# A change to a kernel

A Trainium2 kernel in raw Bass. Each change is traced through the code before it is run; then its result is given, and at the end why.

## The inputs

From the reference program:

~~~python
D_MODEL = 1024
BATCH = 1
SEQ = 256
DEPTH = 1
CTX_LEN = 256
GRID_W = 64
POOL_WINDOWS = (2, 4, 8, 16)
POOL_GROUPS = len(POOL_WINDOWS)
POOL_GROUP_DIM = 128
POOL_WIDTH = POOL_GROUPS * POOL_GROUP_DIM
GLA_HEADS = 4
GLA_DK = D_MODEL // 2
GLA_DV = D_MODEL
GLA_HK = GLA_DK // GLA_HEADS
GLA_HV = GLA_DV // GLA_HEADS
GLA_GATE_RANK = 16
GLA_GATE_NORMALIZER = 16.0
GLA_CHUNK = 64
N_BRANCHES = 2
IN_WIDTHS = (POOL_WIDTH, GLA_DK, GLA_DK, GLA_DV, GLA_DV, N_BRANCHES * D_MODEL, 2 * GLA_GATE_RANK)
IN_SPLITS = tuple(int(s) for s in np.cumsum(IN_WIDTHS)[:-1])
D_IN = int(sum(IN_WIDTHS))
N_GROUPS = 4
EXPERTS_PER_GROUP = 8
N_EXPERTS = N_GROUPS * EXPERTS_PER_GROUP
TOP_K_IN_GROUP = 2
D_EXPERT = D_MODEL // 2
MOD_CHUNKS = 6
EPS = 1e-6
DEPTH_2 = 2
CHUNK = 64
RMS_EPS = 1e-6
DN_WIDTH = D_MODEL // 2
DN_DHEAD = 128
DN_HEADS = DN_WIDTH // DN_DHEAD
DN_CONV = 4
SA_WIDTH = D_MODEL // 4
SA_DHEAD = 64
SA_HEADS = SA_WIDTH // SA_DHEAD
SA_DKV = SA_DHEAD
IDX_HEADS = 4
def setup_inputs(seed=0):
    out = dict(first_inputs(seed))
    for name, value in second_inputs(seed + 1).items():
        if name != "x":
            out[name + "_2"] = value
    return out
def setup_inputs(seed=0):
    import zlib
    import numpy as np
    out = dict(_drawn_inputs(seed))
    spreads = {}
    factors = {'router_grp_b': 8.0,
     'router_exp_b': 4.342,
     'hg_lb_2': 8.0,
     'hg_norm_2': 10.397,
     'gla_onorm_g': 2.914,
     'dn_norm_2': 5.892,
     'g_ffn_post_2': 3.044}
    for name, (base, spread) in spreads.items():
        noise = np.random.default_rng([zlib.crc32(name.encode()), seed]).standard_normal(out[name].shape)
        drawn = base * np.exp(spread * noise) if base else spread * noise
        out[name] = jnp.asarray(drawn.astype(out[name].dtype))
    for name, factor in factors.items():
        out[name] = (out[name] * factor).astype(out[name].dtype)
    return out
~~~

## The kernel

This version passes the check below. Parts that the changes do not touch are left out, as marked.

~~~python
from contextlib import ExitStack
import numpy as np
import concourse.bass as bass
from concourse import mybir
ALU = mybir.AluOpType
ACT = mybir.ActivationFunctionType
F32 = mybir.dt.float32
I32 = mybir.dt.int32
AX = mybir.AxisListType
P = 128
D = 1024
T = 256
KT = D // P
TT = T // P
# ... lines 15 to 31 left out
SLOTS = 64
FEW = 32
FIXED, LARGE = 8, 8
VISITS, GATHERS = 16, 12
PAIRS = N_EXP // 2
# ... lines 37 to 107 left out
    offs, arrs, at = {}, [], 0
# ... lines 109 to 126 left out
    at = 0
# ... lines 128 to 132 left out
def build(nc, W, out):
    offs, _ = constants()
    ctx = ExitStack()
    with ctx:
# ... lines 137 to 157 left out
        xT = sb("xT", [P, KT, T])
# ... lines 159 to 172 left out
        PS = ctx.enter_context(nc.psum_tensor("PS", [P, 8, 512], F32))
# ... lines 174 to 184 left out
        ml = [sem(f"expert_in{i}") for i in range(6)]
        w1_read, w3_read, y_full = sem("w1_read"), sem("w3_read"), sem("y_full")
# ... lines 187 to 192 left out
        def S(name):
            return sem(name)
# ... lines 195 to 197 left out
            def bank(self, pe, key):
                b = self.banks[len(self.at) % len(self.banks)]
                if bank_uses[b]:
                    pe.wait_ge(psum_free[b], bank_uses[b])
                bank_uses[b] += 1
                units_done[0] += 1
                self.at[(self.layer, key)] = (units_done[0], b, bank_uses[b])
                return b
# ... lines 206 to 221 left out
        ph1, ph2, ph3 = Phase(range(1, 8)), Phase(range(4, 8)), Phase([4, 5, 6, 7, 0, 1, 2, 3])
        def th(t):
            return slice(t * P, (t + 1) * P)
# ... lines 225 to 362 left out
        ytok = A2.take(D)
        PT = A2.take(T)
        hid_few = hid.rearrange("p f s -> p (f s)")[:, 0:4 * SLOTS].rearrange("p (f s) -> p f s", f=4)
# ... lines 366 to 404 left out
        sc3 = A3.take(KT, T)
# ... lines 406 to 506 left out
        g2b = A3.view[:, 15360:15360 + KT * P].rearrange("p (k c) -> p k c", k=KT)
# ... lines 508 to 518 left out
        at = 0
# ... lines 520 to 559 left out
        MOD_SLABS = ((0, 1), (2, 3), (4, 5), (6, 7))
        for n, after in enumerate((("u", 0), ("gate", 0), ("gate", 1), ("gate", 3))):
            ks = MOD_SLABS[n]
# ... lines 563 to 591 left out
        LATE_BASE = loaded1[1] + 32 * (T // FEW)
# ... lines 593 to 621 left out
        def _(pe):
# ... lines 623 to 651 left out
            def modulation(h, ns):
                for n in ns:
                    src, arrived, count = first_place(h, n)
                    pe.wait_ge(arrived, count)
                    for k in range(2):
                        for j in range(4):
                            last = mm(PS[32 * j:32 * (j + 1), 0, T * h:T * (h + 1)], csil[:, 2 * n + k, :],
                                      src[:, k, j // 2, (j % 2) * T:(j % 2 + 1) * T],
                                      start=(n == 0 and k == 0), stop=(n == FIRST_PIECES - 1 and k == 1),
                                      skip_group_check=True)
# ... lines 662 to 859 left out
            for h in range(GH):
                for n, group in enumerate(KV_UNITS):
# ... lines 862 to 876 left out
                for t in range(TT):
                    place = slice(t * 256, (t + 1) * 256)
                    mm(PS[:, b, place], scT[:, h, t, :], vtok[:, 2 + t, h * 256:(h + 1) * 256], start=(t == 0),
                       stop=False, skip_group_check=True)
                    for d in range(2):
                        for c in (2 * t, 2 * t + 1):
# ... lines 883 to 885 left out
                            last = mm(PS[r, b, place], qd[:, d, h, c * CH:(c + 1) * CH], st, start=False,
                                      stop=(c == NCH - 1 and d == 1), skip_group_check=True)
# ... lines 888 to 914 left out
            def out_steps(step):
                for j in range(2):
# ... lines 917 to 921 left out
                    elif step == "two":
# ... lines 923 to 944 left out
                    for i in range(2):
                        for k in range(4):
                            last = mm(PS[:, ph1.place((bank, "wo", j)), th(i)], w4[:, k, th(i)], b4[:, k, :],
                                      start=(step in ("one", "two", "five") and i == 0 and k == 0),
                                      stop=(step in ("two", "four", "three") and i == 1 and k == 3), skip_group_check=True)
# ... lines 950 to 984 left out
            def clear(banks):
                for z in banks:
                    mm(PS[:, z, :], ytok[:, 0:P], ytok[:, 0:512], start=True, stop=True)
# ... lines 988 to 992 left out
            mm(PS[:, b, 0:32], C("before"), m32[0][:, 0], start=True, stop=False, skip_group_check=True)
            for o in (32, 64):
                mm(PS[:, b, o:o + 32], C("ones"), m32[0][:, 0], start=False, stop=False, skip_group_check=True)
            clear(range(2, 3))
            pe.wait_ge(S("routing"), 2)
            mm(PS[:, b, 64:96], C("ones"), m32[0][:, 1], start=False, stop=False, skip_group_check=True)
            mm(PS[:, b, 32:64], C("before"), m32[0][:, 1], start=False, stop=True, skip_group_check=True).then_inc(psum_full, 1)
            clear(range(3, 4))
            rounds = pe.alloc_register("rounds")
# ... lines 1002 to 1009 left out
            def scatter(f):
                return mm(PS[:, f // 2, (f % 2) * T:(f % 2 + 1) * T], ytok[:, f * P:(f + 1) * P], PT,
                          start=False, stop=False, skip_group_check=True)
            def expert_slab(s, k):
                return ring[:, s, :].rearrange("p (k n) -> p k n", k=k)
            def weight_rows(e, j, k, spare):
# ... lines 1016 to 1019 left out
                return expert_slab(2 * j + e, KT)[:, k, :]
# ... lines 1021 to 1026 left out
            def visit(i, m, spare, first=False):
# ... lines 1028 to 1030 left out
                for j in range(2):
                    for e in range(2):
                        if j and e and spare:
                            pe.wait_ge(lent_in, i * 8 * len(fourth_parts) + LENT_BASE)
                        elif j and e:
                            pe.wait_ge(ml[3], i * 8 + 8)
                        elif j and spare:
                            pe.wait_ge(wm[2], i * 8 + SPARE_W3_BASE)
                        elif j:
                            pe.wait_ge(ml[2], i * 8 + 8)
                        elif spare:
                            pe.wait_ge(wm[e], i * 8 + SPARE_BASE[e])
                        else:
                            pe.wait_ge(ml[e], i * 8 + 8)
# ... lines 1045 to 1054 left out
                    last.then_inc(w3_read if j else w1_read, 1)
                if not first:
                    pe.wait_ge(S("y_lo"), i - 1)
                    pe.wait_ge(S("y_hi"), i - 1)
# ... lines 1059 to 1064 left out
                if not first:
                    for f in range(KT):
                        last = scatter(f)
# ... lines 1068 to 1071 left out
                for e in range(2):
                    pe.wait_ge(ml[4 + e], i * 16)
                if spare:
                    pe.wait_ge(early_half, loaded1[2] + 64)
                for n, f in [(n, f) for f in range(4) for n in range(2)] if first else [(n, f) for n in range(2) for f in range(4)]:
                    for e in range(2):
                        last = mm(PS[e * SLOTS:(e + 1) * SLOTS, 6 + n, :], hid[:, f, e * SLOTS:(e + 1) * SLOTS],
                                  expert_slab(4 + e, 4)[:, f, n * 512:(n + 1) * 512], start=(f == 0), stop=(f == 3))
                    if first and f == 1 and n:
                        last.then_inc(half_read, 1)
                    if f == 3:
                        last.then_inc(y_full if n else S("y_half"), 1)
            def small_visit(i, m, h, more=True, late=None):
                few = lambda g, e: slice(g * SLOTS + e * FEW, g * SLOTS + (e + 1) * FEW)
# ... lines 1086 to 1088 left out
                for j in range(2):
                    for e in range(2):
                        if j and e and h:
                            pe.wait_ge(lent_in, i * 8 * len(fourth_parts) + LENT_BASE)
                        elif j and e:
                            pe.wait_ge(ml[3], i * 8 + 8)
                        elif j and h:
                            pe.wait_ge(wm[2], i * 8 + SPARE_W3_BASE)
                        elif j:
                            pe.wait_ge(ml[2], i * 8 + 8)
                        elif h:
                            pe.wait_ge(wm[e], i * 8 + SPARE_BASE[e])
                        else:
                            pe.wait_ge(ml[e], i * 8 + 8)
                        if j and h == 0 and e == 0:
                            pe.wait_ge(S("pt_ready"), m - 1)
                        for k in range(KT):
                            for g in range(2):
                                last = mm(PS[few(g, e), 4 + j, 0:256], hg[:, k, few(h, e)],
                                          weight_rows(e, j, k, h)[:, g * 256:(g + 1) * 256],
                                          start=(k == 0), stop=(k == KT - 1))
                    last.then_inc(w3_read if j else w1_read, 1)
                pe.wait_ge(S("y_lo"), i - 1)
                pe.wait_ge(S("y_hi"), i - 1)
                if h == 0:
                    for f in range(KT // 2):
                        scatter(f)
                elif more:
# ... lines 1117 to 1124 left out
                if h == 0:
                    for f in range(KT // 2, KT):
                        last = scatter(f)
                    last.then_inc(S("scattered"), 1)
                else:
                    weights_turn(m)
                pe.wait_ge(S("hid_ready"), i)
# ... lines 1132 to 1149 stand in the diff
                    ph2.freed(pe, ("h2t", 1, g))
                gather(m0)
                for key in (("route", 1), "rank"):
                    ph2.freed(pe, key)
                pe.wait_ge(S("rounds_ready"), 1)
                pe.reg_load(rounds, rounds_i[0:1, 0:1])
                visit(i0, m0, False, first=True)
                with pe.Fori(0, 3) as p:
                    visit(pe.snap(r * VISITS + p * 2 + 2), pe.snap(r * GATHERS + p * 2 + 2), True)
                    visit(pe.snap(r * VISITS + p * 2 + 3), pe.snap(r * GATHERS + p * 2 + 3), False)
                visit(pe.snap(r * VISITS + 8), pe.snap(r * GATHERS + 8), True)
                with pe.Fori(0, 3) as q:
                    m = pe.snap(r * GATHERS + q + 9)
                    small_visit(pe.snap(r * VISITS + q * 2 + 9), m, 0)
                    small_visit(pe.snap(r * VISITS + q * 2 + 10), m, 1)
                m9 = pe.snap(r * GATHERS + GATHERS)
                small_visit(pe.snap(r * VISITS + 15), m9, 0)
                i9 = pe.snap(r * VISITS + 16)
                pe.wait_ge(S("rounds_ready"), 2)
                late = pe.value_load(late_halves[0:1, 0:1], min_val=LATE_BASE + 64 - 32 * (T // FEW), max_val=LATE_BASE + 32)
# ... lines 1170 to 1192 stand in the diff
                pe.wait_ge(ll[i % 3], total3[i % 3] * ph3.layer + loads3[i])
                return ring[:, i % 3, 0:k * n].rearrange("p (k n) -> p k n", k=k)
            def by_feature(w, key, c0, ntile, rhs, K=KT):
                for g in range(0, ntile, 2):
                    tiles(ph3, (key, g // 2), [(half(i), lambda k, f=g + i: w[:, k, c0 + f * P:c0 + (f + 1) * P], rhs)
# ... lines 1198 to 1203 left out
            def turn(key, parts):
                b = ph3.bank(pe, key)
                for i, v in enumerate(parts):
                    last = nc.tensor.transpose(PS[:, b, i * P:(i + 1) * P], v, C("ident"))
                last.then_inc(psum_full, 1)
            for l in range(LAYERS):
# ... lines 1210 to 1229 left out
                def key_part(b, t):
                    for k in range(KT):
                        last = mm(PS[:, b, th(t)], w[:, k, BK0 - BQ0:TOK0], ready[t](k), start=(k == 0), stop=(k == KT - 1))
                    if t:
                        last.then_inc(psum_full, 1)
# ... lines 1235 to 1240 stand in the diff
                query_part(b_bq, w, 0, range(1))
                if l:
                    tail_sums[0]()
                query_part(b_bq, w, 0, range(1, 2))
                w_qi = slab3("bi", n=T)
# ... lines 1246 to 1263 left out
                for t in range(TT):
                    pairs_by_rows("is", qi, kii, t)
# ... lines 1266 to 1271 left out
                def mix_step(unit, step):
# ... lines 1273 to 1279 left out
                    elif step == "two":
                        w4, b4 = raw(0, 1), rows(1, 0)
                    elif step == "five":
# ... lines 1283 to 1285 left out
                    elif step == "six":
# ... lines 1287 to 1290 left out
                    elif step == "seven":
                        pe.wait_ge(S("held_copied"), mix_held(unit, "six"))
                        w4, b4 = mix_sums[unit][0], mix_rows[2]
                    elif step == "three":
# ... lines 1295 to 1300 left out
                    for i in range(2):
                        for k in range(4):
                            last = mm(PS[:, ph3.place((bank, unit)), th(i)], w4[:, k, th(i)], b4[:, k, :],
                                      start=(step in ("one", "two", "five") and i == 0 and k == 0),
                                      stop=(step in ("two", "three", "four") and i == 1 and k == 3), skip_group_check=True)
# ... lines 1306 to 1319 left out
                for i, m in enumerate(("incl", "blk")):
# ... lines 1321 to 1336 left out
                for g in range(4):
                    pe.wait_ge(S("qkv_steps"), due("qkv_steps", g // 2 + 1))
                    tiles(ph3, ("l2", g), [(half(i), lambda k: C("ones"), lambda k, f=2 * g + i: sc3[:, f, :])
# ... lines 1340 to 1435 left out
                for n in range(NCH):
# ... lines 1437 to 1463 left out
                    elif n == 1:
# ... lines 1465 to 1469 left out
                for par, ns in ((0, (0, 2)), (1, (1,))):
                    tiles(ph3, ("hS", par), [
# ... lines 1472 to 1474 left out
                        for j, n in enumerate(ns) for i in range(2)], 1)
# ... lines 1476 to 1478 left out
                for i in range(DNH):
                    for n in range(NCH):
                        o, r_ = (TT * i + n // 2) * CH, chunk(n % 2)
                        mm(PS[:, b_oa[n % 2], o:o + CH], u[r_, n // 2, i, :], QK[r_, i, n // 2, :],
                           start=(i == 0 and n < 2), stop=False, skip_group_check=True)
                for i in range(DNH):
                    for n in range(1, NCH):
                        o = (TT * i + n // 2) * CH
                        last = mm(PS[:, b_oa[n % 2], o:o + CH], Sd[n - 1][:, i, :], eG[:, i, n * CH:(n + 1) * CH],
                                  start=False, stop=(i == DNH - 1 and n >= NCH - 2), skip_group_check=True)
# ... lines 1489 to 1494 left out
                def attended(j, tiles_):
                    w = slab3("out", j)
                    for i in tiles_:
                        for k in (4, 5):
                            mm(PS[:, b_out[j], th(i)], w[:, k, th(i)], cat[:, k, th(0)], start=(i == 0 and k == 4), stop=False,
                               skip_group_check=True)
# ... lines 1501 to 1503 left out
                for g in range(2):
                    for i in range(2):
                        last = mm(PS[:, b_oam[g], half(i)], C("ones"), sc3[:, 2 * g + i, :], start=True, stop=True)
# ... lines 1507 to 1509 left out
                for i in range(2):
                    for n in range(1, NCH):
                        o = (i * TT + n // 2) * CH
                        mm(PS[:, b_oc[n % 2], o:o + CH], Sh[:, n - 1, i, :], eB[:, i, n * CH:(n + 1) * CH],
                           start=(i == 0 and n <= 2), stop=False, skip_group_check=True)
# ... lines 1515 to 1618 left out
                for j in range(FIRST_SUMMED, FFT // 2):
# ... lines 1620 to 1627 left out
                    if j == 3 and l + 1 == LAYERS:
                        pe.wait_ge(S("x_new"), due("x_new", 4))
                        for g in range(2):
                            turn(("xt", g), [xT[:, 4 * g + k, th(1)] for k in range(4)])
# ... lines 1632 to 1640 left out
                def down_product(name, s):
# ... lines 1642 to 1647 left out
                    elif name == "four":
                        w4, b4 = down_quarter(s, 1, 1), down_tokens(s, 4)
                    elif name == "three":
# ... lines 1651 to 1655 left out
                    for i in range(4):
                        for k in range(2):
                            last = mm(PS[:, b, th(i)], w4[:, k, th(i)], b4[:, k, :], start=(s == 0 and i == 0 and k == 0),
                                      stop=(s == DOWN_SUMMED - 1 and i == 3 and k == 1), skip_group_check=True)
                    last.then_inc(S("sum_products"), 1)
                for name, s in order[[n for n, _ in enumerate(order) if order[n] == ("one", "d0")][0]:]:
# ... lines 1662 to 1675 left out
                def out_turned(t, g, b):
                    pe.wait_ge(S("x_new"), due("x_new", 5 + 2 * t + g))
                    for k in range(4):
                        last = nc.tensor.transpose(PS[:, b, th(k)], xT[:, 4 * g + k, th(t)], C("ident"))
# ... lines 1680 to 1698 left out
            def scaled_turned(ks):
                pe.wait_ge(S("f_scaled"), ks[-1] // 2 + 1)
                for k in ks:
                    last = nc.tensor.transpose(PS[:, b_ft[k // 4], th(k % 4)], fT[:, k, th(1)], C("ident"))
                return last
            def token_sums(ks):
                pe.wait_ge(S("sq_f"), due("sq_f", 9 + ks[-1] // 2))
                for k in ks:
# ... lines 1707 to 1714 left out
        def _(sp):
            early = offs["one"][0] + 1
            sp.dma_start(cst[:, 0:early], W["consts"][:, 0:early]).then_inc(consts_in, 16)
            for s, name in enumerate(("ctx", "x")):
# ... lines 1719 to 1726 left out
            def key_half(h):
                ks = slice(KT // 2 * h, KT // 2 * (h + 1))
                sp.dma_start(slot(0)[:, ks], SL1[0][2][:, ks]).then_inc(wl[0] if h else first_keys_in, 16)
# ... lines 1730 to 1732 left out
            for n in range(FIRST_PIECES):
                if n == 2:
                    ph1.read(sp, ("xT", 3))
# ... lines 1736 to 1738 left out
            for i, (name, j, src) in enumerate(SL1[1:], 1):
                if i < 3:
                    sp.wait_ge(S("mod_read"), 2 * i)
                else:
# ... lines 1743 to 1754 left out
                    elif SL1[i - 3][0:2] in SEVEN:
                        sp.wait_ge(S("sum_products"), seven_products(SL1[i - 3][0:2], 7))
                        sp.wait_ge(S("weights_summed"), seven_sums(SL1[i - 3][0:2], 4))
                    elif SL1[i - 3][0] == "mod":
# ... lines 1759 to 1772 left out
            def fetch(s, src, k):
                sp.dma_start(ring[:, s, :].rearrange("p (k n) -> p k n", k=k), src).then_inc(ml[s], 16)
# ... lines 1775 to 1811 left out
            rounds = sp.value_load(rounds_i[0:1, 0:1], min_val=1, max_val=T // FEW)
            visits = sp.snap(rounds * PAIRS)
# ... lines 1814 to 1818 left out
            def refill(v, spare, now, following):
                sp.wait_ge(w1_read, v)
# ... lines 1821 to 1825 left out
                sp.wait_ge(w3_read, v)
                second_matrices_to_come(spare, following)
                sp.wait_ge(y_full, v)
# ... lines 1829 to 1837 left out
            def first_refill(now, following):
# ... lines 1839 to 1841 left out
                sp.wait_ge(w1_read, 1)
                for e in range(2):
                    fetch_half(e, source("moe_w1", following[e]), 1, ml[e])
                sp.wait_ge(w3_read, 1)
# ... lines 1846 to 1849 left out
                sp.wait_ge(y_full, 1)
                for e in range(2):
                    fetch_half(4 + e, source("moe_w2", now[e]), 1, ml[4 + e])
            def late_refill(v, n, now, following):
# ... lines 1854 to 1858 left out
                sp.wait_ge(w3_read, v)
# ... lines 1860 to 1862 left out
                sp.wait_ge(y_full, v)
                if n == 2:
                    for part in range(2):
                        for e in range(2):
                            fetch_half(4 + e, source("moe_w2", now[e]), part, late_half if part else ml[4 + e])
# ... lines 1868 to 1874 left out
            sp.sem_inc(late_half, 32 * (T // FEW))
# ... lines 1876 to 1878 left out
            with sp.Fori(1, sp.snap(rounds * (PAIRS // 2) - 2)) as q:
                for n in range(2):
                    v = sp.snap(q * 2 + 1 + n)
                    refill(v, n == 1, expert_pair(v), expert_pair(sp.snap(q * 2 + 2 + n)))
            sp.wait_ge(S("rounds_ready"), 2)
            lv = sp.value_load(late_visit[0:1, 0:1], min_val=PAIRS - 3, max_val=T // FEW * PAIRS - 3)
            for n in range(3):
                v = sp.snap(lv + n)
                late_refill(v, n, expert_pair(v), expert_pair(sp.snap(lv + n + 1)) if n < 2 else None)
# ... lines 1888 to 1897 stand in the diff
                        if before in last_unit3:
                            ph3.read(sp, last_unit3[before])
                        elif SL3[before][0] in MIXED:
                            sp.wait_ge(S("sum_products"), mix_at(SL3[before][0], MIX_ORDER[SL3[before][0]][6]))
                        elif SL3[before][0] == "up":
# ... lines 1903 to 1905 left out
                        elif SL3[before][1] < DOWN_SUMMED:
# ... lines 1907 to 1912 left out
                    for q, (wn, r0, r1, c0, c1, o) in enumerate(parts):
# ... lines 1914 to 1928 left out
        def _(act):
# ... lines 1930 to 1939 left out
            for n, (dst, src) in enumerate(PARAMS[0:N_FIRST]):
# ... lines 1941 to 1945 left out
            act.sem_inc(S("silu_c"), 1)
            log_exp_table()
            act.wait_ge(x_in, 32)
            A(xn[:, 0, 0, :], xraw[:, 0, 0, :], ACT.Square, accum_out=token_rstd[:, 0:1])
            A(xn[:, 1, 0, :], xraw[:, 1, 0, :], ACT.Square, accum_out=token_rstd[:, 2:3]).then_inc(S("squares"), 1)
# ... lines 1951 to 1977 left out
            for n, (bank, at, tile, j) in enumerate((("vA", 1, 0, 0), ("vD", 5, 2, 1), ("vA", 7, 0, 1))):
# ... lines 1979 to 2045 left out
            for h in range(GH):
# ... lines 2047 to 2050 left out
                A(osq[h], by_tile, ACT.Square).then_inc(psum_free[b], 1)
# ... lines 2052 to 2055 left out
            def seven_copies(key):
                n = SEVEN.index(key)
                for m, (bank, product, dst) in enumerate((("A", 1, seven_place(key, 0, 0)), ("A", 3, seven_place(key, 0, 1)),
# ... lines 2059 to 2078 left out
            def squares_of_x1(t):
                for j in range(2):
                    act.wait_ge(S("x1_new"), 2 * t + j + 1)
                    A(h2n[:, 4 * j:4 * j + 4, th(t)], xT[:, 4 * j:4 * j + 4, th(t)], ACT.Square).then_inc(S("sq2"), 1)
# ... lines 2083 to 2104 left out
            rounds = act.alloc_register("rounds")
            def gathered_low(i):
                act.wait_ge(S("gathered"), act.snap(i * 2 - 1))
                A(hg[:, 0:4, :], PS[:, 6, :].rearrange("p (k s) -> p k s", k=4), ACT.Copy).then_inc(S("hg_lo"), 1)
            def visit(i, m):
                act.wait_ge(w1_read, i)
# ... lines 2111 to 2114 left out
                act.wait_ge(S("y_half"), i)
                A(ytok[:, 0:512], PS[:, 6, :], ACT.Copy).then_inc(S("y_lo"), 1)
            def small_visit(i, m, h, more=True):
                rows = slice(h * SLOTS, (h + 1) * SLOTS)
                act.wait_ge(w1_read, i)
# ... lines 2120 to 2123 left out
                A(hid_few.rearrange("p f s -> p (f s)"), PS[:, 4, 0:256], ACT.Copy).then_inc(S("hid_ready"), 1)
                act.wait_ge(S("y_half"), i)
                A(ytok[rows, 0:512], PS[rows, 6, :], ACT.Copy).then_inc(S("y_lo"), 1)
            with act.Fori(0, rounds) as r:
                gathered_low(act.snap(r * GATHERS + 1))
                act.wait_ge(S("rounds_ready"), 1)
                act.reg_load(rounds, rounds_i[0:1, 0:1])
                with act.Fori(0, 8) as p:
                    visit(act.snap(r * VISITS + p + 1), act.snap(r * GATHERS + p + 1))
                with act.Fori(0, 3) as q:
                    m = act.snap(r * GATHERS + q + 9)
                    small_visit(act.snap(r * VISITS + q * 2 + 9), m, 0)
                    small_visit(act.snap(r * VISITS + q * 2 + 10), m, 1)
                m9 = act.snap(r * GATHERS + GATHERS)
# ... lines 2138 to 2153 stand in the diff
                ph3.layer = l
                def rs3(view, n, key, width=T):
                    b = ph3.read(act, key)
                    return rsqrt_mean(view, n, PS[:, b, 0:width], b, lambda e: ph3.freed(e, key))
                def rs3_all(view, parts):
                    for i, (n, key) in enumerate(parts):
# ... lines 2160 to 2182 left out
                for t in range(TT):
                    for par in range(2):
                        if t:
                            act.wait_ge(S("relu_used"), due("relu_used", par + 1))
                        evac(("is", t, par), relu[:, par], ACT.Relu)
# ... lines 2188 to 2204 left out
                for q_ in range(2):
# ... lines 2206 to 2208 left out
                    A(sc3[:, four, :], cs[:, four, :], ACT.Square).then_inc(S("qkv_steps"), 1)
# ... lines 2210 to 2281 left out
                A(sc3[:, 0:4, :], cat[:, 0:4, :], ACT.Square).then_inc(S("mixer_squares"), 1)
# ... lines 2283 to 2286 left out
                A(sc3[:, 6:8, :], cat[:, 6:8, :], ACT.Square).then_inc(S("mixer_squares"), 1)
                rs3(fT[:, 4:6, :].rearrange("p k t -> p (k t)"), 64, "ocm", 512).then_inc(S("oam_ready"), 1)
                def squares_of(key, t, parts):
                    b = ph3.read(act, key)
                    A(fsq[:, parts, th(t)], PS[:, b, :].rearrange("p (k c) -> p k c", c=P), ACT.Square)\
                        .then_inc(S("sq_f"), 1)
                def squares_of_down(g, t):
                    act.wait_ge(S("first_copied"), due("first_copied", 4 * t + g + 1))
                    A(fsq[:, 2 * g:2 * g + 2, th(t)], fT[:, 2 * g:2 * g + 2, th(t)], ACT.Square).then_inc(S("sq_f"), 1)
                def squares_of_x(n, t):
                    for i in range(2):
                        act.wait_ge(S("x_new"), due("x_new", n + i))
                        A(sc3[:, 4 * i:4 * i + 4, th(t)], xT[:, 4 * i:4 * i + 4, th(t)], ACT.Square)\
# ... lines 2300 to 2375 left out
                for g in range(4):
                    if g == 3 and l + 1 == LAYERS:
# ... lines 2378 to 2380 left out
                        act.sem_inc(S("out_copied"), 1)
# ... lines 2382 to 2390 left out
        def _(dve):
# ... lines 2392 to 2400 left out
            def x_copied(kps):
                for kp in kps:
                    b = ph1.read(dve, ("xT", kp))
                    V.tensor_copy(xT[:, 2 * kp:2 * kp + 2, :], PS[:, b, :].rearrange("p (k t) -> p k t", k=2))\
# ... lines 2405 to 2610 left out
            for h in range(GH):
# ... lines 2612 to 2632 left out
                elif h == 1:
# ... lines 2634 to 2685 left out
            dve.sem_inc(S("og_ready"), 1)
# ... lines 2687 to 2705 left out
            def out_weight_sums(j, ns):
                i, to = where1[("wo", j)], out_weights[j]
                (a11, a12), (a21, a22) = [[seven_quarter(("wo", j), v, k) for k in range(2)] for v in range(2)]
                for n in ns:
                    if n == 1:
                        dve.wait_ge(wl[i % 3], before1[i % 3] + 16 * (i // 3 + 1))
                    elif n % 2 == 0:
# ... lines 2713 to 2724 left out
            for j in range(2):
# ... lines 2726 to 2734 left out
                late = seven_place(unit, 1, 1)
                V.tensor_tensor(late, late, gates(10 + o)[:, :, th(1)], ALU.mult)
# ... lines 2737 to 2750 left out
            def x1_part(step, j):
# ... lines 2752 to 2757 left out
                for i in range(2):
                    k = 4 * j + 2 * v + i
                    ins = V.scalar_tensor_tensor(xT[:, k, th(t)], PS[:, b, th(i)], mod(2, 0, k), xT[:, k, th(t)],
                                                 ALU.mult, ALU.add)
                ins.then_inc(S("fourth_read") if step in READS else psum_free[b], 1)
            def x1_done(t, j):
# ... lines 2764 to 2768 left out
                dve.sem_inc(S("x1_new"), 1)
# ... lines 2770 to 2774 left out
            def h2_norm(t):
                dve.wait_ge(S("rstd2_ready"), t + 1)
                for k in range(KT):
                    V.scalar_tensor_tensor(h2n[:, k, th(t)], xT[:, k, th(t)], ada[:, 2, k:k + 1], rstd2[:, th(t)],
# ... lines 2779 to 2809 left out
            V.memset(ytok[:, 0:512], 0.0).then_inc(S("zeroed"), 1)
# ... lines 2811 to 2827 left out
            dve.sem_inc(S("route_arg"), 1)
# ... lines 2829 to 2840 left out
            V.tensor_scalar(many, PS[:, b, 64 + FIXED:96], float(FEW), None, ALU.is_gt)
# ... lines 2842 to 2853 left out
            def spread(v, four):
                return v[:, :, four].unsqueeze(3).broadcast_to([P, TT, 4, FEW])
            def masks_of_four(four):
                V.tensor_tensor(by_four(sel), C("iota")[:, 0:FEW].unsqueeze(1).unsqueeze(1).broadcast_to([P, TT, 4, FEW]),
# ... lines 2858 to 2868 left out
            link(V.tensor_tensor(m32[5], m32[2], m1[5].unsqueeze(2).broadcast_to([P, TT, N_EXP]), ALU.mult))
            link(V.tensor_tensor(m32[6], m32[4], m1[6].unsqueeze(2).broadcast_to([P, TT, N_EXP]), ALU.mult))
            link(V.tensor_tensor(weights_at[:, :, 0:FIXED], m32[5][:, :, 0:FIXED], m32[6][:, :, 0:FIXED], ALU.add))
            V.tensor_scalar(ranks, m32[7], -1.0, None, ALU.add)
            V.tensor_tensor(weights, m32[5], m32[6], ALU.add).then_inc(S("rounds_ready"), 1)
# ... lines 2874 to 2879 stand in the diff
                V.tensor_tensor(order_at, across(key[:, 0:sorted_n]), along(key[:, 0:sorted_n]), ALU.is_gt)\
                    .then_inc(S("rank_steps"), 1)
                dve.wait_ge(S("rank_steps"), dve.snap(r * 4 + 1))
                V.tensor_reduce(place_of[:, 0:sorted_n], order_at, AX.X, ALU.add).then_inc(S("rank_steps"), 1)
                dve.wait_ge(S("rank_steps"), dve.snap(r * 4 + 2))
# ... lines 2885 to 2893 left out
            def gathered_high(m):
                dve.wait_ge(S("gathered"), dve.snap(m * 2))
                V.tensor_copy(hg[:, 4:8, :], PS[:, 7, :].rearrange("p (k s) -> p k s", k=4)).then_inc(S("hg_hi"), 1)
            def hidden(i):
                dve.wait_ge(S("s1_ready"), i)
                dve.wait_ge(w3_read, i)
                V.tensor_tensor(hidt.rearrange("p (k q) -> p q k", k=4), s1.rearrange("p (q k) -> p q k", k=4),
                                PS[:, 5, :].rearrange("p (q k) -> p q k", k=4), ALU.mult).then_inc(S("hidt_ready"), 1)
            def hidden_few(i):
                dve.wait_ge(S("s1_ready"), i)
                dve.wait_ge(w3_read, i)
# ... lines 2905 to 2907 left out
            def weights_turned(m):
                dve.wait_ge(S("pt_turned"), m)
                dve.wait_ge(S("scattered"), m)
                V.tensor_copy(PT, PS[:, 5, 0:T]).then_inc(S("pt_ready"), 1)
            def y_high(i, to=slice(0, P), src=slice(0, P)):
                dve.wait_ge(y_full, i)
                V.tensor_copy(ytok[to, 512:1024], PS[src, 7, :]).then_inc(S("y_hi"), 1)
# ... lines 2915 to 2922 left out
            def four(i0, m, following):
# ... lines 2924 to 2927 left out
                if following is not None:
# ... lines 2929 to 2931 left out
                if following is not None:
                    gathered_high(m + 1)
                weights_turned(m)
                if following is not None:
# ... lines 2936 to 2938 left out
            with dve.Fori(0, rounds) as r:
                m0 = dve.snap(r * GATHERS + 1)
# ... lines 2941 to 2943 left out
                with dve.Fori(0, FIXED // 2 - 1) as p:
                    pair(dve.snap(r * VISITS + p + 1), dve.snap(r * GATHERS + p + 1), bass.ds(p * 2 + 2, 2), masks, weigh)
                dve.wait_ge(S("routing"), 4)
                with dve.Fori(0, LARGE // 2) as p:
                    pair(dve.snap(r * VISITS + p + FIXED // 2), dve.snap(r * GATHERS + p + FIXED // 2),
                         bass.ds(p * 2 + FIXED, 2), masks, weigh)
                pair(dve.snap(r * VISITS + 8), dve.snap(r * GATHERS + 8), slice(first_few, first_few + 4),
                     masks_of_four, weigh_four)
                with dve.Fori(0, 3) as q:
                    four(dve.snap(r * VISITS + q * 2 + 9), dve.snap(r * GATHERS + q + 9), bass.ds(q * 4 + first_few + 4, 4))
                four(dve.snap(r * VISITS + 15), dve.snap(r * GATHERS + GATHERS), None)
                V.tensor_scalar(ranks_at[:, :, 0:first_few], ranks_at[:, :, 0:first_few], -float(SLOTS), None, ALU.add)\
                    .then_inc(S("rank_steps"), 1)
                V.tensor_scalar(ranks_at[:, :, first_few:], ranks_at[:, :, first_few:], -float(FEW), None, ALU.add)\
# ... lines 2958 to 2967 stand in the diff
                                                 ALU.mult, ALU.add)
                    if k % 4 == 3:
                        ins.then_inc(S("x2_new"), 1)
            v2 = lambda v: v.rearrange("p (j t) -> p j t", j=2)
            for l in range(LAYERS):
                ph3.layer = l
                def norm(name, t, at):
                    a = row_at(ROWS_B, name)
                    for k in range(KT):
                        V.scalar_tensor_tensor(hT[:, k, th(t)], xT[:, k, th(t)], colsL[:, at, a + k:a + k + 1], rs[:, th(t)],
                                               ALU.mult, ALU.mult).then_inc(S("h_ready3"), 1)
                if l == 0:
                    for t in range(TT):
                        dve.wait_ge(S("x2_new"), 2 * t + 2)
                        dve.wait_ge(S("rs0_ready"), t + 1)
                        for k in range(KT):
                            V.scalar_tensor_tensor(hT[:, k, th(t)], xT[:, k, th(t)], gmix[:, k:k + 1], rs[:, th(t)],
# ... lines 2985 to 3021 left out
                def index_scores(t):
                    n = 0
                    for par in range(2):
                        ph3.freed(dve, ("is", t, par))
# ... lines 3026 to 3051 left out
                dve.sem_inc(S("conv_ready"), 1)
# ... lines 3053 to 3057 left out
                dve.sem_inc(S("Gc_ready"), 1)
# ... lines 3059 to 3070 left out
                dve.sem_inc(S("conv_ready"), 1)
# ... lines 3072 to 3105 left out
                dve.sem_inc(S("conv_ready"), 1)
# ... lines 3107 to 3110 left out
                dve.sem_inc(S("MT_ready"), 1)
# ... lines 3112 to 3118 left out
                def mix_add(unit, n):
# ... lines 3120 to 3123 left out
                    if bank:
# ... lines 3125 to 3128 left out
                        dve.sem_inc(S("fourth_read"), 1)
# ... lines 3130 to 3134 left out
                for t in range(TT):
# ... lines 3136 to 3140 left out
                    dve.sem_inc(S("kvb_ready"), 1)
# ... lines 3142 to 3176 left out
                for t in range(TT):
# ... lines 3178 to 3181 left out
                    dve.sem_inc(S("kvb_ready"), 1)
                for lv in range(1, 6):
# ... lines 3184 to 3193 left out
                    if l == 0 and lv < 5:
                        dve.wait_ge(S("rsf_ready"), 1)
                        for k in (2 * lv - 2, 2 * lv - 1):
                            ins = V.scalar_tensor_tensor(xT[:, k, :], xT[:, k, :], colA("final_norm_g", k), rsf, ALU.mult,
# ... lines 3198 to 3205 left out
                for v_, size in enumerate((64, 32, 16)):
# ... lines 3207 to 3219 left out
                def levels_scaled(levels):
                    flat = lambda v: v.rearrange("p i t -> p (i t)")
                    for side, v in enumerate((cq, kc)):
# ... lines 3223 to 3428 left out
                def whole(t):
                    for g in range(4):
# ... lines 3431 to 3435 left out
                        dve.sem_inc(S("first_copied"), 1)
# ... lines 3437 to 3449 left out
            for g in range(4):
                if g == 3:
# ... lines 3452 to 3454 left out
                    dve.sem_inc(S("out_copied"), 1)
# ... lines 3456 to 3460 left out
                dve.sem_inc(S("first_copied"), 1)
# ... lines 3462 to 3473 left out
        def _(pool):
# ... lines 3475 to 3484 left out
            nc.gpsimd.tensor_tensor(gmix, gf, colsL[:, 0, 0:KT], ALU.mult).then_inc(S("g2_ready"), 1)
            nc.gpsimd.tensor_scalar(g2e, g2e, EPS, None, ALU.add).then_inc(S("g2_ready"), 1)
# ... lines 3487 to 3503 left out
            pool.sem_inc(S("routing"), 1)
            pool.wait_ge(S("g2_ready"), 3)
            nc.gpsimd.tensor_copy(g2b, g2e.unsqueeze(2).broadcast_to([P, KT, P])).then_inc(S("g2_ready"), 1)
            for t in range(TT):
                for i in range(2):
                    pool.wait_ge(S("sq3"), 2 * t + i + 1)
# ... lines 3510 to 3512 left out
                    pool.sem_inc(S("part_sums"), 1)
# ... lines 3514 to 3613 left out
~~~

## The check

Each version is built for the chip and then run in the instruction-level simulator with its race detector on. The run must end, and the outputs must be finite and agree with the reference within bounds. A version can fail by a data race, a semaphore race, a deadlock, NaN or inf, wrong values, a read of memory that it has not written, or a refusal by the build. The simulator fills memory that was never written with NaN and refuses most reads of bytes that still belong to an earlier tile.

## Change 1, to the kernel above

~~~diff
--- before.py
+++ after.py
@@ -1132,18 +1132,19 @@
                 if h and more:
                     pe.wait_ge(S("hg_lo"), m + 1)
                     pe.wait_ge(S("hg_hi"), m + 1)
-                for f in range(4):
-                    if f == 0:
-                        for e in range(2):
-                            pe.wait_ge(ml[4 + e], i * 16)
-                    elif f == 2 and late is not None:
+                for e in range(2):
+                    pe.wait_ge(ml[4 + e], i * 16)
+                in_turn = [(f, n) for f in range(4) for n in range(2)]
+                if late is not None:
+                    in_turn[4:] = [(f, n) for n in range(2) for f in (2, 3)]
+                for at, (f, n) in enumerate(in_turn):
+                    if at == 4 and late is not None:
                         pe.wait_ge(late_half, late)
-                    for n in range(2):
-                        for e in range(2):
-                            last = mm(PS[few(1 - h if n else h, e), 6 + n, :], hid_few[:, f, e * FEW:(e + 1) * FEW],
-                                      expert_slab(4 + e, 4)[:, f, n * 512:(n + 1) * 512], start=(f == 0), stop=(f == 3))
-                        if f == 3:
-                            last.then_inc(y_full if n else S("y_half"), 1)
+                    for e in range(2):
+                        last = mm(PS[few(1 - h if n else h, e), 6 + n, :], hid_few[:, f, e * FEW:(e + 1) * FEW],
+                                  expert_slab(4 + e, 4)[:, f, n * 512:(n + 1) * 512], start=(f == 0), stop=(f == 3))
+                    if f == 3:
+                        last.then_inc(y_full if n else S("y_half"), 1)
             with pe.Fori(0, rounds) as r:
                 i0, m0 = pe.snap(r * VISITS + 1), pe.snap(r * GATHERS + 1)
                 for g in range(2):
@@ -1170,23 +1171,25 @@
                 small_visit(i9, m9, 1, more=False, late=pe.snap(late + r * 32))
                 pe.wait_ge(S("y_lo"), i9)
                 pe.wait_ge(S("pt_ready"), m9)
-                for f in range(KT):
-                    if f == 4:
-                        pe.wait_ge(S("y_hi"), i9)
-                    last = scatter(f)
-                    if f == 3:
-                        last.then_inc(S("moe_lo"), 1)
+                for t in range(TT):
+                    for f in range(KT):
+                        if t == 0 and f == 4:
+                            pe.wait_ge(S("y_hi"), i9)
+                        o = (f % 2) * T + t * P
+                        last = mm(PS[:, f // 2, o:o + P], ytok[:, f * P:(f + 1) * P], PT[:, th(t)], start=False, stop=False,
+                                  skip_group_check=True)
+                        if t == 0 and f % 4 == 3:
+                            last.then_inc(S("moe_lo"), 1)
                 last.then_inc(S("scattered"), 1)
             pe.wait_ge(S("g2_ready"), 4)
-            for t in range(TT):
-                b = ph3.bank(pe, ("entry", t))
+            b_entry = [ph3.bank(pe, ("entry", t)) for t in range(TT)]
+            def entry_sums(t):
                 for k in range(KT):
                     if k % 4 == 0:
                         pe.wait_ge(S("sq3"), 2 * t + k // 4 + 1)
-                    last = mm(PS[:, b, 0:P], g2b[:, k, :], sc3[:, k, th(t)], start=(k == 0), stop=(k == KT - 1))
+                    last = mm(PS[:, b_entry[t], 0:P], g2b[:, k, :], sc3[:, k, th(t)], start=(k == 0), stop=(k == KT - 1))
                 last.then_inc(psum_full, 1)
-                if t == 0:
-                    pe.wait_ge(S("x2_new"), 4)
+            entry_sums(0)
             half = lambda i: slice(i * T, (i + 1) * T)
             def slab3(name, j=0, k=KT, n=512):
                 i = where3[(name, j)]
@@ -1235,6 +1238,9 @@
                 b_qi = ph3.bank(pe, ("qi", 0))
                 b_key = ph3.bank(pe, "keys")
                 key_part(b_key, 0)
+                if l == 0:
+                    entry_sums(1)
+                    pe.wait_ge(S("x2_new"), 4)
                 b_tk = ph3.bank(pe, "tk")
                 token_part(b_tk, 0)
                 b_bq = ph3.bank(pe, ("bq", 0))
@@ -1888,10 +1894,10 @@
             for l in range(LAYERS):
                 ph3.layer = l
                 for i, (name, j, parts) in enumerate(SL3):
-                    if l == 0 and i in (0, 2):
-                        sp.wait_ge(w3_read if i else w1_read, visits)
-                        if i:
-                            sp.sem_inc(S("g2_ready"), 1)
+                    if l == 0 and i == 0:
+                        sp.wait_ge(w1_read, visits)
+                        sp.wait_ge(w3_read, visits)
+                        sp.sem_inc(S("g2_ready"), 1)
                     if l or i >= 3:
                         before = (i - 3) % len(SL3)
                         ph3.layer = l - (i < 3)
@@ -2138,16 +2144,21 @@
                 small_visit(act.snap(r * VISITS + 15), m9, 0)
                 small_visit(act.snap(r * VISITS + 16), m9, 1, more=False)
             log_exp_table()
-            for t in range(TT):
-                for i in range(2):
-                    act.wait_ge(S("x2_new"), 2 * t + i + 1)
-                    A(sc3[:, 4 * i:4 * i + 4, th(t)], xT[:, 4 * i:4 * i + 4, th(t)], ACT.Square).then_inc(S("sq3"), 1)
             ph3.layer = 0
-            for t in range(TT):
+            def entry_squares(t, i):
+                act.wait_ge(S("x2_new"), 2 * t + i + 1)
+                A(sc3[:, 4 * i:4 * i + 4, th(t)], xT[:, 4 * i:4 * i + 4, th(t)], ACT.Square).then_inc(S("sq3"), 1)
+            def entry_root(t):
                 b = ph3.read(act, ("entry", t))
                 A(rs[:, th(t)], PS[:, b, 0:P], ACT.Ln, scale=1.0 / D, bias=C("eps_squared")).then_inc(psum_free[b], 1)
                 ph3.freed(act, ("entry", t))
                 A(rs[:, th(t)], rs[:, th(t)], ACT.Exp, scale=-0.5).then_inc(S("rs0_ready"), 1)
+            entry_squares(0, 0)
+            entry_squares(0, 1)
+            entry_squares(1, 0)
+            entry_root(0)
+            entry_squares(1, 1)
+            entry_root(1)
             v2 = lambda v: v.rearrange("p (j t) -> p j t", j=2)
             half = lambda i: slice(i * T, (i + 1) * T)
             for l in range(LAYERS):
@@ -2874,6 +2885,7 @@
             dve.wait_ge(S("rounds_ready"), 1)
             rounds = dve.value_load(rounds_i[0:1, 0:1], min_val=1, max_val=T // FEW)
             dve.sem_inc(S("scattered"), 1)
+            dve.sem_inc(S("moe_lo"), 1)
             across = lambda v: v.unsqueeze(1).broadcast_to([P, sorted_n, sorted_n])
             along = lambda v: v.unsqueeze(2).broadcast_to([P, sorted_n, sorted_n])
             def places(r):
@@ -2958,10 +2970,12 @@
                     .then_inc(S("rank_steps"), 1)
                 dve.wait_ge(S("rank_steps"), dve.snap(r * 4 + 4))
                 masks(slice(0, 2))
-            dve.wait_ge(S("moe_lo"), rounds)
+            dve.wait_ge(S("moe_lo"), dve.snap(rounds * 2))
             for t in range(TT):
                 for k in range(KT):
                     if t == 0 and k == 4:
+                        dve.wait_ge(S("moe_lo"), dve.snap(rounds * 2 + 1))
+                    elif t and k == 0:
                         dve.wait_ge(S("scattered"), dve.snap(rounds * GATHERS + 1))
                     o = (k % 2) * T + t * P
                     ins = V.scalar_tensor_tensor(xT[:, k, th(t)], PS[:, k // 2, o:o + P], mod(5, 0, k), xT[:, k, th(t)],
~~~

### Trace

1. The hunks, in order.
- Hunk 1, PE `small_visit`: the `ml[4 + e]` waits move ahead of the loop. With `late`, the last four (f, n) pairs are reordered. It touches banks 6 and 7, `y_half`, `y_full` and `late_half`.
- Hunk 2, PE round end: the last scatter is split by token half t, in banks 0 to 3, and `moe_lo` gets two increments a round. `b_entry` takes both banks first, `entry_sums(0)` stays, and the `x2_new` 4 wait leaves.
- Hunk 3, PE layer 0: `entry_sums(1)` and `wait_ge(x2_new, 4)` now follow `key_part(b_key, 0)`.
- Hunk 4, SP: the `w3_read` wait and the `g2_ready` increment move from slab 2 to slab 0.
- Hunk 5, ScalarE: squares and roots are interleaved, touching `sc3`, `rs`, `sq3` and `rs0_ready`.
- Hunk 6, VectorE: one added `sem_inc(moe_lo, 1)`.
- Hunk 7, VectorE: new waits on `moe_lo` and `scattered` around the reads of banks 0 to 3.

2. Hunk 1. Without `late`, the order is (0,0), (0,1), ... (3,1), as before. With `late`, positions 4 to 7 are (2,0), (3,0), (2,1), (3,1). `late_half` is waited at position 4, before any f = 2 read. Each bank still sees f = 0 to 3 in order, with `start` at f = 0. `y_half` fires at (3,0), after bank 6's last write, and the two later pairs write bank 7 only. Both semaphores still count one per visit, so the hunk closes.

3. Scatter addresses. The output columns are `o = (f % 2) * T + t * P`, 128 wide, in bank `f // 2`.
- t = 0, f = 0 to 3: bank 0 columns 0:128 and 256:384, then bank 1 the same.
- t = 0, f = 4 to 7: banks 2 and 3, the same columns.
- t = 1, f = 0 to 7: banks 0, 0, 1, 1, 2, 2, 3, 3, columns 128:256 and 384:512.

`PT[:, th(t)]` matches the columns, and `start=False` still accumulates. The sums equal the old ones.

4. `moe_lo` counts. VectorE seeds 1. Round r adds one at (t = 0, f = 3) and one at (t = 0, f = 7). For `rounds` = 1 the values run 1, 2, 3. The wait for 2 is met at f = 3 and the wait for 3 at f = 7. For `rounds` = 2 the first round leaves 3, so the waits for 4 and 5 fall on the last round's f = 3 and f = 7. For `rounds` = 8 they are 16 and 17. Can different increments meet the wait for 2? The seed precedes it on VectorE's own queue, and the Trainium skill, "TensorE: Matmul & The Clock Gate", states that matmuls complete in program order. The counts are unambiguous. `scattered` has a seed of 1 and 12 a round, so `rounds * GATHERS + 1` is met by the last t = 1 matmul, ahead of the t = 1 reads.

5. Does VectorE read a bank that the PE is still writing? After `wait_ge(moe_lo, rounds * 2)` VectorE runs `scalar_tensor_tensor(xT[:, k, th(t)], PS[:, k // 2, o:o + P], ...)` for t = 0, k = 0 to 3. It reads bank 0 columns 0:128 and 256:384, then bank 1, on all 128 partitions. The PE has no wait between t = 0, f = 4 (`y_hi`) and the end of the loop. It goes on to t = 1, f = 0, 1, writing bank 0 columns 128:256 and 384:512, then to bank 1. No semaphore orders these writes against VectorE's t = 0 reads: `scattered` is waited only at `t and k == 0`. The same holds for k = 4 to 7: `moe_lo` at `rounds * 2 + 1` fires with all of t = 1 still to come, and t = 1, f = 4 to 7 writes banks 2 and 3.

In the old code `moe_lo` fired at f = 3 of a full-width scatter, so banks 0 and 1 were finished, and `scattered` covered banks 2 and 3 at k = 4. The columns in the new code are disjoint, so no value is read early. The Trainium skill, "PSUM — Partial Sum Buffer", states that two engines on one bank and quadrant collide even at different addresses, and that the guard must be by bank. Here all four quadrants are shared. This is an unordered PE write against a VectorE read in banks 0 to 3, and it is present for every value of `rounds`.

6. Bank rotation for `entry`. `ph3` cycles 4, 5, 6, 7, 0, 1, 2, 3. The two entry units took the first two places before and take them now, since no other `bank` call lay between them. Both calls now precede the sums, and no assignment changes.

7. Fill order and `psum_full`. `bank` numbers units by `units_done` at allocation. Entry 1 is allocated second, but its `then_inc(psum_full, 1)` now comes after `b_qi`, `b_key` and `key_part(b_key, 0)`. `key_part` increments only `if t`, so t = 0 adds nothing. Whether a unit between `entry_sums(0)` and this point increments `psum_full` is in lines left out.

8. Deadlock among PE, ScalarE and VectorE? ScalarE runs squares (0,0), (0,1), (1,0), needing `x2_new` 1, 2, 3, and `sq3` counts 1, 2, 3. `entry_root(0)` needs `entry_sums(0)`, which needs `sq3` 2. Squares (1,1) need `x2_new` 4 and make `sq3` 4, in the same numbering as before. VectorE's four `x2_new` increments depend only on the scatter. `key_part(b_key, 0)` reads `ready[0]`, whose VectorE step waits `rs0_ready` 1, given before the last squares. `entry_sums(1)` needs `sq3` 3 and 4, which depend on no later PE work. VectorE's t = 1 norm waits `rs0_ready` 2, which follows `entry_sums(1)`. The printed lines form no cycle.

9. The moved `x2_new` 4 wait. It keeps the PE out of banks 0 to 3 until VectorE has read them. If `qi` and `keys` are the third and fourth units they take banks 6 and 7, and `b_tk`, the fifth, takes bank 0 just after the wait. Whether other `bank` calls lie before `b_qi` is in lines left out. On the printed calls the wait stands in time.

10. Hunk 4. SP still increments `g2_ready` only after `w3_read` reaches `visits`, and once. Slab 0 now waits for more than before. Slabs 1 and 2 are issued on SP after that wait, so slab 2 keeps its guard. `w3_read` comes from the expert visits, which do not depend on these loads.

11. Weighing. Steps 2, 3, 4, 6, 8 and 10 close on printed lines. Steps 7 and 9 hang on unprinted lines and show no fault. Step 5 is certain as a missing order: the t = 1 scatter writes share banks 0 to 3 with VectorE's t = 0 reads, with no wait between them. It is met right after the expert rounds, before anything in steps 7 and 9. The bytes are disjoint, so a check by address alone would let the version through, but a bank conflict counts as a race. The forecast is a data race on PSUM bank 0.

Verdict before the run: it fails with a data race (chance of passing: 20 in 100).

### Result

The version failed with a data race.

~~~text
PsumBankConflict: PSUM bank conflict (core 0): DVE READ(PS) and the earlier PE WRITE(PS) both use PSUM bank 0, partitions 0-31, and nothing orders them: the earlier instruction is PE instruction #2438 and engine DVE is only synchronized with PE instructions through #2432.
Prior Instruction I-2425 :  PE Matmult out=[dt.float32@PS_set+384:[[4096, 128], [1, 128]]] in=[dt.float32@arena_set+9856:[[22100, 128], [1, 128]], dt.float32@arena_set+8832:[[22100, 128], [1, 128]]] start_tensor_calc=False stop_tensor_calc=False tile_size=(128, 128) tile_position=(0, 0) 
Current Instruction I-10476 : DVE TensorScalarPtr wait:S[moe_lo]>=R[DVE_tmp_10473] out=[dt.float32@xT_set:[[2048, 128], [1, 128]]] in=[dt.float32@PS_set:[[4096, 128], [1, 128]], dt.float32@mods_set+80:[[96, 128], [1, 1]], dt.float32@xT_set:[[2048, 128], [1, 128]]] op0=AluOpType.mult reverse0=False op1=AluOpType.add reverse1=False apply_transpose=False is_tensor_scalar_addr=False is_scalar_tensor_tensor=True is_tensor_tensor_scan=False negate_second_output=False 
~~~

## Trying a fix

Step 5 found it: PE #2438 is the t = 1, f = 1 scatter at `PS`+384, six after #2432, f = 3 of t = 0. DVE's read follows #2432 only. Both halves of a bank must be written before `moe_lo` or `scattered` releases it; finishing banks in turn adds no wait.

~~~diff
--- before.py
+++ after.py
@@ -1172,6 +1172,6 @@
                 pe.wait_ge(S("y_lo"), i9)
                 pe.wait_ge(S("pt_ready"), m9)
-                for t in range(TT):
-                    for f in range(KT):
+                for f in range(KT):
+                    for t in range(TT):
                         if t == 0 and f == 4:
                             pe.wait_ge(S("y_hi"), i9)
@@ -1179,5 +1179,5 @@
                         last = mm(PS[:, f // 2, o:o + P], ytok[:, f * P:(f + 1) * P], PT[:, th(t)], start=False, stop=False,
                                   skip_group_check=True)
-                        if t == 0 and f % 4 == 3:
+                        if t and f == 3:
                             last.then_inc(S("moe_lo"), 1)
                 last.then_inc(S("scattered"), 1)
@@ -2886,5 +2886,4 @@
             rounds = dve.value_load(rounds_i[0:1, 0:1], min_val=1, max_val=T // FEW)
             dve.sem_inc(S("scattered"), 1)
-            dve.sem_inc(S("moe_lo"), 1)
             across = lambda v: v.unsqueeze(1).broadcast_to([P, sorted_n, sorted_n])
             along = lambda v: v.unsqueeze(2).broadcast_to([P, sorted_n, sorted_n])
@@ -2971,10 +2970,8 @@
                 dve.wait_ge(S("rank_steps"), dve.snap(r * 4 + 4))
                 masks(slice(0, 2))
-            dve.wait_ge(S("moe_lo"), dve.snap(rounds * 2))
+            dve.wait_ge(S("moe_lo"), rounds)
             for t in range(TT):
                 for k in range(KT):
                     if t == 0 and k == 4:
-                        dve.wait_ge(S("moe_lo"), dve.snap(rounds * 2 + 1))
-                    elif t and k == 0:
                         dve.wait_ge(S("scattered"), dve.snap(rounds * GATHERS + 1))
                     o = (k % 2) * T + t * P
~~~

`moe_lo` now counts one a round, after all writes to banks 0 and 1; `scattered` covers banks 2 and 3 before k = 4. Column sums, the `y_hi` wait and the last `scattered` increment keep their meaning. The new entry order, the moved `x2_new` wait and the SP waits stay. The remaining risk is a fault hidden behind the first, chiefly `psum_full` order or bank rotation through left-out lines, so a pass is likely but not certain. Chance of passing: 80 in 100.

The patched version passed the check.

The run confirms that no conflict on banks 0 to 3 remains in the simulator; the patched version was not run on a chip. It cures the fault: each bank is complete before its release. It gives up the head start of VectorE's t = 0 reads of a bank over the t = 1 products into the same bank, and the second `moe_lo` increment, so k = 4 again awaits the whole scatter. The scatter keeps its two halves, but its release points are again those before the change. The entry and SP hunks passed together, none tested alone.

## Why change 1 failed

The rule is in the message and in the Trainium skill, "PSUM — Partial Sum Buffer": two engines on one bank and quadrant collide even at disjoint columns. By that page, on a chip the execute then ends with status 1004 and the reader mostly gets wrong data, so the version is wrong there too whenever the two overlap (not run on a chip). Before the change, the full-width `scatter(f)` finished banks 0 and 1 before `moe_lo`, and `scattered` guarded banks 2 and 3.

The trace in hindsight. The forecast was right, and step 5 decided it. Its second finding, banks 2 and 3 read after `rounds * 2 + 1`, was never reached; the patched version removes it by awaiting `scattered` at k = 4. The message bears out step 11: the checker judges two engines' accesses to PSUM by bank and quadrant, not by address. Steps 7 and 9 rested on left-out lines. The patched version keeps that code, so those doubts close for the simulator only.

To carry over. When a PSUM-writing loop is split by columns so that a reader can start early, check that the semaphore increment the reader waits for follows every PE write to that whole bank and quadrant, not just to the columns being read, except writes that another wait orders after the read.
